# Two modulated blocks: convolution, squared-ReLU MLP, two attentions and gated FFN

A Trainium2 kernel in Tile, and a series of changes to it. Each change is traced through the code, then its result is given.

Activations are kept with features on the 128 partitions and 256 tokens on the free axis, and most are stored as a high and low float32r pair so that `mm` forms three products per weight block. `take` streams weights through four `wf` slots one block ahead, the Tensor engine accumulates into five `mm` and three `aux` PSUM slots, and the Scalar and Vector engines evict. The convolution loop runs 16 blocks, with 31 taps each on the Vector engine, on Pool after a first tap on the Scalar engine, or as diagonal matmuls, and `into_mean` gathers the layer-norm mean. Modulation vectors are computed by generator jobs that `step` advances between blocks at a set pace, and attention heads are generator stages that `advance` moves along. The scheduler orders every read after its write from the recorded accesses, and a tile waits at its first write for a free slot of its tag.

## The inputs

The reference program's inputs, by name, type and shape:

~~~text
x: float32 [1, 256, 2048]
c: float32 [1, 2048]
norm1_g: float32 [1, 2048]
norm2_g: float32 [1, 2048]
mod_w: float32 [1, 2048, 12288]
mod_b: float32 [1, 12288]
mlp_w1: float32 [1, 2048, 8192]
mlp_w2: float32 [1, 8192, 2048]
conv_w_in: float32 [1, 2048, 4096]
conv_b_in: float32 [1, 4096]
conv_dw_w: float32 [1, 31, 2048]
conv_dw_b: float32 [1, 2048]
conv_ln_g: float32 [1, 2048]
conv_ln_b: float32 [1, 2048]
conv_w_out: float32 [1, 2048, 2048]
conv_b_out: float32 [1, 2048]
moba_w_qkv: float32 [0, 2048, 6144]
moba_q_g: float32 [0, 128]
moba_k_g: float32 [0, 128]
moba_w_o: float32 [0, 2048, 2048]
fox_w_in: float32 [0, 2048, 8208]
fox_b_f: float32 [0, 16]
fox_q_g: float32 [0, 128]
fox_k_g: float32 [0, 128]
fox_w_o: float32 [0, 2048, 2048]
c_2: float32 [1, 2048]
w_ada_2: float32 [1, 2048, 12288]
b_ada_2: float32 [1, 12288]
norm1_w_2: float32 [1, 2048]
w_in_2: float32 [1, 2048, 8704]
q_norm_w_2: float32 [1, 128]
k_norm_w_2: float32 [1, 128]
nat_rpb_2: float32 [1, 8, 15, 31]
w_oa_2: float32 [1, 1024, 2048]
w_ob_2: float32 [1, 1024, 2048]
w_out_2: float32 [1, 2048, 2048]
norm2_w_2: float32 [1, 2048]
w_ffn_gate_2: float32 [1, 2048, 5632]
w_ffn_up_2: float32 [1, 2048, 5632]
w_ffn_down_2: float32 [1, 5632, 2048]
final_w_2: float32 [2048]
~~~

## The kernel

This version passes the check below.

~~~python
import math
from contextlib import ExitStack
import numpy as np
import concourse.bass as bass
import concourse.tile as tile
from concourse import mybir
F32 = mybir.dt.float32
F32R = mybir.dt.float32r
AF = mybir.ActivationFunctionType
ALU = mybir.AluOpType
AX = mybir.AxisListType
P = 128
D = 2048
KB = D // P
S = 256
HD = 128
GRID_W = 64
NA_ROWS = 8
NA_COLS = 16
CONV_W = 31
D_FF = 8192
D_FF2 = 5632
EPS = 1e-6
SCALE = HD ** -0.5
FF_GROUPS = (16, 14, 14)
AHEAD = 1
CONV_PACE = 0.9
ON_PE = (True, True, False)
LN_STEPS = 0
WOUT_PACE = 1.0
MLP_PACE = 0.62
MERGE_PACE = 1.9
FFN_PACE = 0.18
QKV_PACE = 0.1
NATIVE = (0, 3, 4, 7, 8, 10, 11, 12, 14, 15)
PE_CONV = (15,)
NDIAG = 20
NPROD = 4
LAG = 1
POOL_LAG = 50
POOL_CONV = (2, 6, 10)
QKV_ORDER = [8, 9, 10, 11, *range(8)] + [b + i for i in range(8) for b in (12, 20, 28)]
_VEC = [
    ("c", 16), ("c_2", 16), ("norm1_g", 16), ("norm2_g", 16), ("mod_b", 96),
    ("conv_b_in", 32), ("conv_dw_b", 16), ("conv_ln_g", 16), ("conv_ln_b", 16),
    ("conv_b_out", 16), ("norm1_w_2", 16), ("norm2_w_2", 16), ("b_ada_2", 96),
    ("final_w_2", 16), ("q_norm_w_2", 1), ("k_norm_w_2", 1), ("conv_dw_w", 16 * CONV_W),
]
VOFF = {}
_o = 0
for _n, _w in _VEC:
    VOFF[_n] = _o
    _o += _w
NVEC = _o
C_ID, C_COS, C_SIN, C_ROT, C_FLIP, C_MASK, NCONST = 0, 128, 384, 640, 768, 896, 960
class Builder:
    def __init__(self, ctx, tc, a):
        self.tc, self.nc, self.a = tc, tc.nc, a
        pool = lambda n, b, **k: ctx.enter_context(tc.tile_pool(name=n, bufs=b, **k))
        self.big = pool("big", 1)
        self.wp = pool("wp", 4)
        self.sp = pool("sp", 4)
        self.tp = pool("tp", 8)
        self.ps = pool("ps", 5, space=bass.MemoryType.PSUM)
        self.n = 0
        self.jobs = []
        self.rate = self.due = 0.0
        self.stages = []
        self.ndiag = 0
        self.plan, self.ahead = self.weights(), []
    def nm(self, s):
        self.n += 1
        return f"{s}_{self.n}"
    def t1(self, w=S):
        return self.tp.tile([P, w], F32, tag="t1", name=self.nm("t1"))
    def t2(self):
        return self.tp.tile([P, 2, S], F32, tag="t2", bufs=2, name=self.nm("t2"))
    def small(self, w=16):
        return self.tp.tile([P, w], F32, tag="sm", bufs=4, name=self.nm("sm"))
    def keep(self, shape, name):
        return self.big.tile(shape, F32, tag=name, name=name)
    def mmps(self):
        return self.ps.tile([P, 2 * S], F32, tag="mm", name=self.nm("mm"))
    def aux(self):
        return self.ps.tile([P, 2 * S], F32, tag="aux", bufs=3, name=self.nm("aux"))
    def vec(self, name, i=0, n=1):
        o = VOFF[name] + i
        return self.vecs[:, o:o + n]
    def split(self, hi, lo, src):
        self.nc.scalar.copy(hi, src)
        self.nc.vector.tensor_tensor(out=lo, in0=src, in1=hi, op=ALU.subtract)
    def weights(self):
        a = self.a
        out = []
        for j in range(16):
            out += [(a["conv_in"][16 + j], 16, j not in NATIVE), (a["conv_in"][j], 16)]
        out += [(a["conv_out"][j], 16) for j in range(16)]
        for g in range(4):
            out += [(a["w1"][g * 16 + j], 16) for j in range(16)]
            out += [(a["w2"][j][:, g * D:(g + 1) * D], 16) for j in range(16)]
        out += [(a["win"][b], 16) for b in QKV_ORDER]
        out += [(a["win"][b], 16) for b in (36, 52)]
        for j in range(16):
            if j < 15:
                out += [(a["win"][b + j + 1], 16) for b in (36, 52)]
            out.append((a["oab"][j], 16))
        out += [(a["wout"][j], 16) for j in range(16)]
        f0 = 0
        for n in FF_GROUPS:
            out += [((a["wg"] if j % 2 == 0 else a["wu"])[f0 + j // 2], 16) for j in range(2 * n)]
            out += [(a["wd"][j][:, f0 * P:(f0 + n) * P], n) for j in range(16)]
            f0 += n
        return out
    def take(self):
        while self.plan and len(self.ahead) <= AHEAD:
            self.ahead.append(self.load_w(*self.plan.pop(0)))
        return self.ahead.pop(0)
    def load_w(self, src, nk=16, parted=True):
        w = self.wp.tile([P, nk, P], F32, tag="wf", name=self.nm("wf"))
        self.nc.sync.dma_start(out=w, in_=src.rearrange("p (k c) -> p k c", c=P))
        if not parted:
            return w
        parts = []
        for k0 in range(0, nk, 8):
            n = min(8, nk - k0)
            wh = self.sp.tile([P, n, P], F32R, tag="wh", name=self.nm("wh"))
            wl = self.sp.tile([P, n, P], F32R, tag="wl", name=self.nm("wl"))
            self.split(wh, wl, w[:, k0:k0 + n, :])
            parts.append((wh, wl))
        return parts
    def mm(self, ps, w, k, x, first, last):
        wh, wl = w[k // 8]
        h, l = wh[:, k % 8, :], wl[:, k % 8, :]
        full = x.rearrange("p a t -> p (a t)")
        def main():
            self.nc.tensor.matmul(ps, lhsT=h, rhs=full, start=first, stop=last, skip_group_check=True)
        def corr():
            self.nc.tensor.matmul(ps[:, :S], lhsT=l, rhs=x[:, 0, :], start=False, stop=False, skip_group_check=True)
        if last:
            corr()
            main()
        else:
            main()
            corr()
    def mm_one(self, w, x, nk):
        ps = self.mmps()
        for k in range(nk):
            wh, wl = w[k // 8]
            h, l = wh[:, k % 8, :], wl[:, k % 8, :]
            for i, (a, b) in enumerate(((h, 0), (h, 1), (l, 0))):
                self.nc.tensor.matmul(ps[:, :S], lhsT=a, rhs=x[:, k, b], start=(k == 0 and i == 0),
                                      stop=(k == nk - 1 and i == 2))
        return ps
    def mm_group(self, ws, x, ks, xs=None):
        xs = xs or ks
        pss = [self.mmps() for _ in ws]
        for i, (k, kx) in enumerate(zip(ks, xs)):
            for ps, w in zip(pss, ws):
                self.mm(ps, w, k, x[:, kx], i == 0, i == len(ks) - 1)
        return pss
    def linear(self, n, x, nk, evict, step=None, lead=3):
        j = 0
        while j < n:
            g = lead if j == 0 else 1
            g = min(g, n - j)
            ws = [self.take() for i in range(g)]
            pss = self.mm_group(ws, x, list(range(nk)))
            for i in range(g):
                evict(j + i, pss[i])
                if step:
                    step()
            j += g
    def total(self, ps, bias=None, out=None):
        nc = self.nc
        tb = self.t1()
        s = self.t1() if out is None else out
        if bias is None:
            nc.scalar.copy(tb, ps[:, S:])
        else:
            nc.scalar.activation(tb, ps[:, S:], AF.Identity, bias=bias)
        nc.vector.tensor_tensor(out=s, in0=ps[:, :S], in1=tb, op=ALU.add)
        return s
    def mod_part(self, src, part, cvec, bias, out):
        nc = self.nc
        H = D // 2
        red = self.small()
        for half in range(2):
            acc = self.wp.tile([P, H], F32, tag="acc", bufs=1, name=self.nm("acc"))
            c0 = part * D + half * H
            for k in range(0, KB, 2):
                w = self.wp.tile([P, 2, H], F32, tag="wf", name=self.nm("wm"))
                nc.sync.dma_start(out=w, in_=src[k * P:(k + 2) * P, c0:c0 + H].rearrange("(k p) c -> p k c", p=P))
                for i in range(2):
                    if k + i == 0:
                        nc.vector.tensor_scalar_mul(acc, w[:, 0], cvec[:, 0:1])
                    else:
                        nc.vector.scalar_tensor_tensor(out=acc, in0=w[:, i], scalar=cvec[:, k + i:k + i + 1], in1=acc,
                                                       op0=ALU.mult, op1=ALU.add)
                yield
            for g in range(2):
                tr = self.aux()
                for j in range(4):
                    nc.tensor.transpose(tr[:, j * P:(j + 1) * P], acc[:, (4 * g + j) * P:(4 * g + j + 1) * P],
                                        self.ident)
                nc.vector.tensor_reduce(out=red[:, 8 * half + 4 * g:8 * half + 4 * g + 4],
                                        in_=tr.rearrange("p (j k) -> p j k", k=P), op=ALU.add, axis=AX.X)
        nc.vector.tensor_add(out=out, in0=red, in1=bias)
        yield
    def mod_part_pe(self, src, part, cpad, bias, out):
        nc = self.nc
        row = self.aux()
        for k in range(KB):
            w = self.wp.tile([P, D], F32, tag="wf", name=self.nm("wm"))
            nc.sync.dma_start(out=w, in_=src[k * P:(k + 1) * P, part * D:(part + 1) * D])
            for j in range(4):
                nc.tensor.matmul(row[32 * j:32 * j + 32, :], lhsT=cpad[:, k], rhs=w[:, j * 512:(j + 1) * 512],
                                 start=(k == 0), stop=(k == KB - 1), skip_group_check=True)
            yield
        rows = self.t2().rearrange("p a t -> p (a t)")
        nc.scalar.copy(rows, row)
        tr = self.aux()
        for b in range(4):
            nc.tensor.transpose(tr[:, b * P:(b + 1) * P], rows[:, b * P:(b + 1) * P], self.ident)
        nc.vector.tensor_tensor(out=out.rearrange("p (j b) -> p j b", j=4),
                                in0=tr.rearrange("p (b j c) -> p j b c", b=4, j=4)[:, :, :, 0],
                                in1=bias.rearrange("p (j b) -> p j b", j=4), op=ALU.add)
        yield
    def run(self, gen):
        for _ in gen:
            pass
    def pace(self, rate, wait=0):
        self.rate, self.due = rate, -wait * rate
    def step(self, n=None):
        self.due += self.rate if n is None else n
        while self.due >= 1 and self.jobs:
            self.due -= 1
            while self.jobs:
                try:
                    next(self.jobs[0])
                    break
                except StopIteration:
                    self.jobs.pop(0)
        if not self.jobs:
            self.due = 0.0
    def flush(self):
        while self.jobs:
            self.step(1)
    def advance(self):
        for g in list(self.stages):
            try:
                next(g)
            except StopIteration:
                self.stages.remove(g)
    def rstd(self, ps, out=None):
        nc = self.nc
        v, y, t = self.t1(), self.t1(), self.t1()
        nc.scalar.activation(y, ps, AF.Abs_reciprocal_sqrt, bias=self.eps)
        nc.vector.tensor_scalar_add(v, ps, EPS)
        nc.vector.tensor_tensor(out=t, in0=y, in1=y, op=ALU.mult)
        nc.vector.scalar_tensor_tensor(out=t, in0=t, scalar=-0.5, in1=v, op0=ALU.mult, op1=ALU.mult)
        r = self.t1() if out is None else out
        nc.vector.scalar_tensor_tensor(out=r, in0=t, scalar=1.5, in1=y, op0=ALU.add, op1=ALU.mult)
        return r
    def warm_rsqrt(self, src):
        d = self.small(1)
        self.nc.scalar.activation(d, src, AF.Abs_reciprocal_sqrt, scale=0.0, bias=self.eps)
    def square_sum(self, ps, src, j):
        nc = self.nc
        if j == 0:
            self.sqs = self.tp.tile([P, S], F32, tag="sqs", bufs=1, name=self.nm("sqs"))
            nc.scalar.activation(self.sqs, src, AF.Square)
            return
        sq = self.t1()
        nc.scalar.activation(sq, src, AF.Square)
        if j < KB - 1:
            nc.vector.tensor_tensor(out=self.sqs, in0=self.sqs, in1=sq, op=ALU.add)
        if j == KB - 2:
            nc.tensor.matmul(ps, lhsT=self.ones_d, rhs=self.sqs, start=True, stop=False)
        if j == KB - 1:
            nc.tensor.matmul(ps, lhsT=self.ones_d, rhs=sq, start=False, stop=True)
    def sq_into(self, ps, src, first, last, ones=None):
        sq = self.t1()
        self.nc.scalar.activation(sq, src, AF.Square)
        self.nc.tensor.matmul(ps, lhsT=self.ones_d if ones is None else ones, rhs=sq, start=first, stop=last)
    def norm_to(self, dst, ps, a, b):
        nc = self.nc
        r = self.rstd(ps)
        for kb in range(KB):
            h = self.t1()
            nc.vector.scalar_tensor_tensor(out=h, in0=self.x[:, kb], scalar=a[:, kb:kb + 1], in1=r,
                                           op0=ALU.mult, op1=ALU.mult)
            nc.scalar.activation(dst[:, kb, 0], h, AF.Identity, bias=b[:, kb:kb + 1])
            nc.vector.scalar_tensor_tensor(out=dst[:, kb, 1], in0=h, scalar=b[:, kb:kb + 1], in1=dst[:, kb, 0],
                                           op0=ALU.add, op1=ALU.subtract)
    def gain(self, name, sc, g):
        t = self.keep([P, 16], name)
        self.nc.vector.scalar_tensor_tensor(out=t, in0=sc, scalar=1.0, in1=g, op0=ALU.add, op1=ALU.mult)
        return t
    def actHL(self, tag):
        return self.big.tile([P, KB, 2, S], F32R, tag=tag, name=self.nm(tag))
    def head_norm_rope(self, q, w):
        nc = self.nc
        ps = self.aux()
        self.sq_into(ps[:, :S], q, True, True, ones=self.ones_h)
        r = self.rstd(ps[:, :S])
        nc.vector.scalar_tensor_tensor(out=q, in0=q, scalar=w, in1=r, op0=ALU.mult, op1=ALU.mult)
        yield
        yield
        rot = self.aux()
        nc.tensor.matmul(rot[:, :S], lhsT=self.rot, rhs=q, start=True, stop=True)
        ta, tb = self.t1(), self.t1()
        nc.vector.tensor_tensor(out=ta, in0=q, in1=self.cos, op=ALU.mult)
        nc.vector.tensor_tensor(out=tb, in0=rot[:, :S], in1=self.sin, op=ALU.mult)
        nc.vector.tensor_tensor(out=q, in0=ta, in1=tb, op=ALU.add)
    def tokens_first(self, v, out):
        nc = self.nc
        tr = self.aux()
        for kb in range(2):
            nc.tensor.transpose(tr[:, kb * P:(kb + 1) * P], v[:, kb * P:(kb + 1) * P], self.ident)
        nc.scalar.copy(out, tr[:, :S])
    def attend(self, q, k, v, dst, bias=None):
        nc = self.nc
        sc = self.aux()
        for b in range(2):
            nc.tensor.matmul(sc[:, b * S:(b + 1) * S], lhsT=q[:, b * P:(b + 1) * P], rhs=k,
                             start=(b == 0), stop=(b == 1), skip_group_check=True)
        p = self.t2()
        m, l = self.small(2), self.small(2)
        if bias is None:
            src = sc.rearrange("p (b k) -> p b k", b=2)
            scale = SCALE
        else:
            src = p
            scale = 1.0
            for b in range(2):
                nc.vector.scalar_tensor_tensor(out=p[:, b], in0=sc[:, b * S:(b + 1) * S], scalar=SCALE, in1=bias[b],
                                               op0=ALU.mult, op1=ALU.add)
        nc.vector.tensor_reduce(out=m, in_=src, op=ALU.max, axis=AX.X)
        nc.vector.tensor_scalar_mul(m, m, -scale)
        for b in range(2):
            nc.scalar.activation(p[:, b], src[:, b], AF.Exp, scale=scale, bias=m[:, b:b + 1],
                                 accum_out=l[:, b:b + 1])
        nc.vector.reciprocal(l, l)
        for b in range(2):
            nc.vector.tensor_scalar_mul(p[:, b], p[:, b], l[:, b:b + 1])
        yield
        yield
        tr = self.aux()
        for kb in range(2):
            for b in range(2):
                nc.tensor.transpose(tr[:, kb * S + b * P:kb * S + (b + 1) * P], p[:, b, kb * P:(kb + 1) * P], self.ident)
        pt = self.t2()
        nc.scalar.copy(pt.rearrange("p a t -> p (a t)"), tr)
        yield
        o = self.aux()
        for kb in range(2):
            nc.tensor.matmul(o[:, :S], lhsT=v[:, kb * P:(kb + 1) * P], rhs=pt[:, kb], start=(kb == 0), stop=(kb == 1))
        self.split(dst[:, 0], dst[:, 1], o[:, :S])
    def build(self):
        nc, a = self.nc, self.a
        vecs = self.vecs = self.keep([P, NVEC], "vecs")
        const = self.keep([P, NCONST], "const")
        late_v, late_c = VOFF["conv_dw_w"], C_ID + P
        nc.sync.dma_start(out=vecs[:, :late_v], in_=a["vecs"][:, :late_v])
        nc.sync.dma_start(out=const[:, :late_c], in_=a["const"][:, :late_c])
        self.cos, self.sin = const[:, C_COS:C_COS + S], const[:, C_SIN:C_SIN + S]
        self.rot, self.flip = const[:, C_ROT:C_ROT + P], const[:, C_FLIP:C_FLIP + P]
        self.ident = const[:, C_ID:C_ID + P]
        mask = const[:, C_MASK:C_MASK + GRID_W]
        self.ones_d = self.keep([P, P], "ones_d")
        nc.vector.memset(self.ones_d, 1.0 / D)
        self.eps = self.keep([P, 1], "eps")
        nc.vector.memset(self.eps, EPS)
        self.ones_h = self.keep([P, P], "ones_h")
        nc.vector.memset(self.ones_h, 1.0 / HD)
        x = self.x = self.keep([P, KB, S], "x")
        nc.sync.dma_start(out=x, in_=a["xT"].rearrange("p (k t) -> p k t", t=S))
        sc = self.keep([P, 32], "silu_c")
        nc.scalar.activation(sc, vecs[:, 0:32], AF.Silu)
        mods = self.keep([P, 192], "mods")
        mod = lambda b, i: mods[:, b * 96 + i * 16:b * 96 + (i + 1) * 16]
        co = self.big.tile([P, KB * S + KB * 32 + NDIAG * P + NPROD * S], F32, tag="m", name="co")
        d0 = KB * S + KB * 32
        diag = co[:, d0:d0 + NDIAG * P].rearrange("p (n c) -> p n c", c=P)
        prods = co[:, d0 + NDIAG * P:].rearrange("p (n t) -> p n t", t=S)
        cpad = co[:, KB * S:KB * S + KB * 32].rearrange("p (k c) -> p k c", c=32)
        co = co[:, :KB * S].rearrange("p (k t) -> p k t", t=S)
        nc.vector.memset(cpad, 0.0)
        nc.vector.tensor_copy(cpad[:, :, 0:1], sc[:, 0:16].unsqueeze(2))
        def mod_job_pe(i):
            return self.mod_part_pe(a["mod_w"], i, cpad, self.vec("mod_b", i * 16, 16), mod(0, i))
        def mod_job(b, i):
            return self.mod_part(a["mod_w"] if b == 0 else a["w_ada"], i, sc[:, b * 16:(b + 1) * 16],
                                 self.vec("mod_b" if b == 0 else "b_ada_2", i * 16, 16), mod(b, i))
        SH1, SC1, G1, SH2, SC2, G2 = range(6)
        st = self.aux()
        for kb in range(KB):
            self.square_sum(st[:, :S], x[:, kb], kb)
        xn = self.big.tile([P, KB, S], F32, tag="uHL", name="xn")
        r = self.rstd(st[:, :S])
        for kb in range(KB):
            nc.vector.tensor_tensor(out=xn[:, kb], in0=x[:, kb], in1=r, op=ALU.mult)
        self.run(mod_job_pe(SC1))
        self.run(mod_job_pe(SH1))
        nc.sync.dma_start(out=vecs[:, late_v:], in_=a["vecs"][:, late_v:])
        nc.sync.dma_start(out=const[:, late_c:], in_=a["const"][:, late_c:])
        a1 = self.gain("a1", mod(0, SC1), self.vec("norm1_g", 0, 16))
        h = self.actHL("hHL")
        for kb in range(KB):
            nc.scalar.activation(xn[:, kb], xn[:, kb], AF.Identity, scale=a1[:, kb:kb + 1],
                                 bias=mod(0, SH1)[:, kb:kb + 1])
            self.split(h[:, kb, 0], h[:, kb, 1], xn[:, kb])
        self.jobs = [mod_job_pe(i) if pe else mod_job(0, i) for i, pe in zip((G1, SC2, SH2), ON_PE)]
        self.pace(CONV_PACE)
        mean = self.aux()
        late, summed = [], []
        def into_mean(now):
            for due, i in [t for t in late if t[0] <= now]:
                late.remove((due, i))
                nc.tensor.matmul(mean[:, :S], lhsT=self.ones_d, rhs=co[:, i], start=not summed,
                                 stop=(len(summed) == KB - 1))
                summed.append(i)
        def conv_block(i, u):
            dst = co[:, i]
            w = lambda j: self.vec("conv_dw_w", i * CONV_W + j)
            if i in PE_CONV:
                acc = self.mmps()
                for j in range(CONV_W - 1, -1, -1):
                    s = CONV_W - 1 - j
                    d = diag[:, self.ndiag % NDIAG]
                    self.ndiag += 1
                    nc.scalar.activation(d, self.ident, AF.Identity, scale=w(j))
                    nc.tensor.matmul(acc[:, s:S], lhsT=d, rhs=u[:, :S - s], start=(s == 0), stop=(j == 0),
                                     skip_group_check=True)
                nc.scalar.activation(dst, acc[:, :S], AF.Identity, bias=self.vec("conv_dw_b", i))
                return
            if i in POOL_CONV:
                nc.scalar.activation(dst, u, AF.Identity, scale=w(CONV_W - 1), bias=self.vec("conv_dw_b", i))
                for j in range(CONV_W - 2, -1, -1):
                    s = CONV_W - 1 - j
                    pr = prods[:, j % NPROD, :S - s]
                    nc.gpsimd.tensor_scalar_mul(pr, u[:, :S - s], w(j))
                    nc.gpsimd.tensor_tensor(out=dst[:, s:], in0=dst[:, s:], in1=pr, op=ALU.add)
                return
            acc = self.mmps()[:, :S]
            nc.vector.tensor_scalar_mul(acc, u, w(CONV_W - 1))
            for j in range(CONV_W - 2, -1, -1):
                s = CONV_W - 1 - j
                nc.vector.scalar_tensor_tensor(out=acc[:, s:], in0=u[:, :S - s], scalar=w(j), in1=acc[:, s:],
                                               op0=ALU.mult, op1=ALU.add)
            nc.scalar.activation(dst, acc, AF.Identity, bias=self.vec("conv_dw_b", i))
        for i in range(KB):
            sg = self.t1()
            if i in NATIVE:
                w = self.take()
                ps = self.mmps()
                for k in range(KB):
                    nc.tensor.matmul(ps[:, :S], lhsT=w[:, k], rhs=xn[:, k], start=(k == 0), stop=(k == KB - 1))
                nc.scalar.activation(sg, ps[:, :S], AF.Sigmoid, bias=self.vec("conv_b_in", i + 16))
            else:
                s = self.total(self.mm_group([self.take()], h, list(range(KB)))[0])
                nc.scalar.activation(sg, s, AF.Sigmoid, bias=self.vec("conv_b_in", i + 16))
            self.step()
            ps = self.mm_one(self.take(), h, KB)
            u = self.tp.tile([P, S], F32, tag="u", bufs=4, name=self.nm("u"))
            nc.vector.scalar_tensor_tensor(out=u, in0=ps[:, :S], scalar=self.vec("conv_b_in", i), in1=sg,
                                           op0=ALU.add, op1=ALU.mult)
            self.step()
            conv_block(i, u)
            late.append((i + (POOL_LAG if i in POOL_CONV else LAG), i))
            into_mean(i)
        into_mean(99)
        self.warm_rsqrt(sg[:, 0:1])
        var = self.aux()
        for kb in range(KB):
            nc.vector.tensor_tensor(out=co[:, kb], in0=co[:, kb], in1=mean[:, :S], op=ALU.subtract)
            self.sq_into(var[:, :S], co[:, kb], kb == 0, kb == KB - 1)
        r = self.rstd(var[:, :S])
        while len(self.jobs) > 1:
            self.step(1)
        self.step(LN_STEPS)
        self.pace(WOUT_PACE)
        s = self.actHL("uHL")
        for kb in range(KB):
            nc.vector.tensor_tensor(out=co[:, kb], in0=co[:, kb], in1=r, op=ALU.mult)
            t = self.t1()
            nc.scalar.activation(t, co[:, kb], AF.Silu, scale=self.vec("conv_ln_g", kb),
                                 bias=self.vec("conv_ln_b", kb))
            self.split(s[:, kb, 0], s[:, kb, 1], t)
        def residual(j, ps, g, stat=None, part=None):
            if stat is not None and j == KB - 1:
                src = x[:, j]
                if part is not None:
                    src = part[:, j]
                    nc.vector.scalar_tensor_tensor(out=src, in0=src, scalar=g[:, j:j + 1], in1=x[:, j],
                                                   op0=ALU.mult, op1=ALU.add)
                t = self.t1()
                nc.vector.scalar_tensor_tensor(out=t, in0=ps[:, S:], scalar=g[:, j:j + 1], in1=src,
                                               op0=ALU.mult, op1=ALU.add)
                nc.vector.scalar_tensor_tensor(out=x[:, j], in0=ps[:, :S], scalar=g[:, j:j + 1], in1=t,
                                               op0=ALU.mult, op1=ALU.add)
                self.square_sum(stat, x[:, j], j)
                return
            t = self.total(ps)
            if part is not None:
                nc.vector.tensor_tensor(out=t, in0=t, in1=part[:, j], op=ALU.add)
            nc.vector.scalar_tensor_tensor(out=x[:, j], in0=t, scalar=g[:, j:j + 1], in1=x[:, j],
                                           op0=ALU.mult, op1=ALU.add)
            if stat is not None:
                self.square_sum(stat, x[:, j], j)
        def partial(j, ps, part, first):
            if first:
                self.total(ps, out=part[:, j])
            else:
                t = self.total(ps)
                nc.vector.tensor_tensor(out=part[:, j], in0=part[:, j], in1=t, op=ALU.add)
        g1 = self.keep([P, 16], "g1")
        nc.vector.tensor_scalar_add(g1, mod(0, G1), 1.0)
        st = self.aux()
        for j in range(16):
            ps = self.mm_one(self.take(), s, KB)
            t = self.t1()
            nc.scalar.activation(t, ps[:, :S], AF.Identity, bias=self.vec("conv_b_out", j))
            nc.vector.scalar_tensor_tensor(out=x[:, j], in0=t, scalar=g1[:, j:j + 1], in1=x[:, j],
                                           op0=ALU.mult, op1=ALU.add)
            self.square_sum(st[:, :S], x[:, j], j)
            self.step()
        self.flush()
        a2 = self.gain("a2", mod(0, SC2), self.vec("norm2_g", 0, 16))
        h = self.actHL("hHL")
        self.norm_to(h, st[:, :S], a2, mod(0, SH2))
        self.jobs = [mod_job(0, G2)] + [mod_job(1, i) for i in (SC1, SH1, G1)]
        self.pace(MLP_PACE, 4)
        g2 = self.keep([P, 16], "g2")
        st = self.aux()
        ya = self.big.tile([P, KB, S], F32, tag="m", name="ya1")
        for g in range(4):
            u = self.actHL("uHL")
            def ev_up(j, ps, u=u):
                t, r, v = self.total(ps), self.t1(), self.t1()
                nc.scalar.activation(r, t, AF.Relu)
                nc.scalar.activation(v, r, AF.Square)
                self.split(u[:, j, 0], u[:, j, 1], v)
            self.linear(16, h, KB, ev_up, step=self.step,
                        lead=3 if g == 0 else 1)
            if g < 3:
                self.linear(16, u, KB, lambda j, ps, g=g: partial(j, ps, ya, g == 0), step=self.step, lead=1)
            else:
                self.flush()
                nc.vector.tensor_scalar_add(g2, mod(0, G2), 1.0)
                self.linear(16, u, KB, lambda j, ps: residual(j, ps, g2, st[:, :S], ya), lead=1)
        self.flush()
        a3 = self.gain("a3", mod(1, SC1), self.vec("norm1_w_2", 0, 16))
        h = self.actHL("hHL")
        self.norm_to(h, st[:, :S], a3, mod(1, SH1))
        NB = 8 * 6 * GRID_W
        att = self.big.tile([P, NB + 19 * S], F32, tag="m", name="att")
        bias = att[:, :NB].rearrange("p (h i c) -> p h i c", h=8, i=6)
        rows = att[:, NB:].rearrange("p (n t) -> p n t", t=S)
        kv, qg, vr = rows[:, 0:4], rows[:, 4:12], rows[:, 16:19]
        qk = rows[:, 12:16].rearrange("p (i n) t -> p i n t", n=2)
        rpb = a["rpb"]
        def build_bias():
            for hh in range(8):
                raw = self.t2().rearrange("p a t -> p (a t)")[:, :6 * GRID_W]
                for rl in range(2):
                    src = bass.AP(tensor=rpb.tensor, offset=(hh * 15 + 5 - rl) * 127, ap=[[1, 64], [127, 6], [1, 64]])
                    nc.sync.dma_start(out=raw[rl * 64:(rl + 1) * 64].rearrange("p (i c) -> p i c", i=6), in_=src)
                yield
                ps = self.aux()
                nc.tensor.matmul(ps[:, :6 * GRID_W], lhsT=self.flip, rhs=raw, start=True, stop=True)
                nc.vector.tensor_tensor(out=bias[:, hh], in0=ps[:, :6 * GRID_W].rearrange("p (i c) -> p i c", i=6),
                                        in1=mask.unsqueeze(1).to_broadcast([P, 6, GRID_W]), op=ALU.add)
        y = self.actHL("uHL")
        self.stages = [build_bias()]
        def value(t, out):
            self.tokens_first(t, out)
            yield
        def gqa(i):
            yield from self.attend(qg[:, i], kv[:, i // 4], kv[:, 2 + i // 4], y[:, i])
        def nat(t, i):
            v = vr[:, i % 3]
            self.tokens_first(t, v)
            bb = bias[:, i].rearrange("p i c -> p (i c)")
            yield from self.attend(qk[:, i % 2, 0], qk[:, i % 2, 1], v, y[:, 8 + i],
                                   bias=(bb[:, 2 * GRID_W:6 * GRID_W], bb[:, :4 * GRID_W]))
        def ev_qkv(j, ps):
            blk = QKV_ORDER[j]
            new = None
            if blk < 10:
                t = qg[:, blk] if blk < 8 else kv[:, blk - 8]
                self.total(ps, out=t)
                new = self.head_norm_rope(t, self.vec("q_norm_w_2" if blk < 8 else "k_norm_w_2"))
            elif blk < 12:
                new = value(self.total(ps), kv[:, blk - 8])
            elif blk < 28:
                n, i = (blk - 12) // 8, (blk - 12) % 8
                self.total(ps, out=qk[:, i % 2, n])
                if n:
                    new = gqa(i)
            else:
                new = nat(self.total(ps), blk - 28)
            self.advance()
            if new is not None:
                self.stages.append(new)
        self.jobs = [mod_job(1, SC2), mod_job(1, SH2)]
        self.pace(QKV_PACE)
        self.linear(len(QKV_ORDER), h, KB, ev_qkv, step=self.step)
        m = self.actHL("m")
        def gates(j):
            out = []
            for b in (36 + j, 52 + j):
                g = self.t1()
                nc.scalar.activation(g, self.total(self.mm_group([self.take()], h, list(range(16)))[0]),
                                     AF.Sigmoid)
                out.append(g)
                self.advance()
            return out
        nxt = gates(0)
        for j in range(16):
            sa, sb = nxt
            if j < 15:
                nxt = gates(j + 1)
            while self.stages:
                self.advance()
            w = self.take()
            oa = self.total(self.mm_group([w], y, list(range(8)))[0])
            nc.vector.tensor_tensor(out=sa, in0=sa, in1=oa, op=ALU.mult)
            ob = self.total(self.mm_group([w], y, list(range(8, 16)))[0])
            nc.vector.tensor_tensor(out=sb, in0=sb, in1=ob, op=ALU.mult)
            nc.vector.tensor_tensor(out=sa, in0=sa, in1=sb, op=ALU.add)
            self.split(m[:, j, 0], m[:, j, 1], sa)
            self.step(MERGE_PACE)
        self.flush()
        self.warm_rsqrt(sb[:, 0:1])
        st = self.aux()
        self.linear(16, m, KB,
                    lambda j, ps: residual(j, ps, mod(1, G1), st[:, :S]), lead=1)
        a4 = self.gain("a4", mod(1, SC2), self.vec("norm2_w_2", 0, 16))
        h = self.actHL("hHL")
        self.norm_to(h, st[:, :S], a4, mod(1, SH2))
        self.jobs = [mod_job(1, G2)]
        self.pace(FFN_PACE, 4)
        st = self.aux()
        ya = self.big.tile([P, KB, S], F32, tag="m", name="ya2")
        f0 = 0
        for gi, n in enumerate(FF_GROUPS):
            u = self.actHL("uHL")
            tmp = {}
            def ev_ff(j, ps, u=u, tmp=tmp):
                t = self.total(ps)
                if j % 2 == 0:
                    g = self.t1()
                    nc.scalar.activation(g, t, AF.Silu)
                    tmp[j] = g
                else:
                    g = tmp.pop(j - 1)
                    v = self.t1()
                    nc.vector.tensor_tensor(out=v, in0=t, in1=g, op=ALU.mult)
                    self.split(u[:, j // 2, 0], u[:, j // 2, 1], v)
            self.linear(2 * n, h, KB, ev_ff,
                        step=self.step, lead=3 if gi == 0 else 1)
            if gi < 2:
                self.linear(16, u, n, lambda j, ps, gi=gi: partial(j, ps, ya, gi == 0), step=self.step, lead=1)
            else:
                self.flush()
                self.warm_rsqrt(u[:, n - 1, 0, 0:1])
                def ev_last(j, ps):
                    residual(j, ps, mod(1, G2), st[:, :S], ya)
                    if j < KB - 1:
                        nc.scalar.activation(ya[:, j], x[:, j], AF.Identity, scale=self.vec("final_w_2", j))
                self.linear(16, u, n, ev_last, lead=1)
            f0 += n
        r = self.rstd(st[:, :S])
        out = a["out"].rearrange("p (k t) -> p k t", t=S)
        k0 = 0
        for n in (4, 4, 4, 2, 2):
            for kb in range(k0, k0 + n):
                if kb < KB - 1:
                    nc.vector.tensor_tensor(out=ya[:, kb], in0=ya[:, kb], in1=r, op=ALU.mult)
                else:
                    nc.vector.scalar_tensor_tensor(out=ya[:, kb], in0=x[:, kb], scalar=self.vec("final_w_2", kb),
                                                   in1=r, op0=ALU.mult, op1=ALU.mult)
            nc.sync.dma_start(out=out[:, k0:k0 + n], in_=ya[:, k0:k0 + n])
            k0 += n
def _constants():
    f = np.float32
    t = np.arange(S)
    inv = (f(10000.0) ** (-np.arange(0, 64, 2, dtype=f) / f(64))).astype(f)
    ang = np.concatenate([(t // GRID_W).astype(f)[:, None] * inv, (t % GRID_W).astype(f)[:, None] * inv], axis=1)
    c = np.zeros((P, NCONST), f)
    c[:, C_COS:C_COS + S] = np.repeat(np.cos(ang).T, 2, axis=0)
    c[:, C_SIN:C_SIN + S] = np.repeat(np.sin(ang).T, 2, axis=0)
    for i in range(HD // 2):
        c[2 * i + 1, C_ROT + 2 * i] = -1.0
        c[2 * i, C_ROT + 2 * i + 1] = 1.0
    for r in range(2):
        for i in range(GRID_W):
            c[r * GRID_W + GRID_W - 1 - i, C_FLIP + r * GRID_W + i] = 1.0
    c[:, C_ID:C_ID + P] = np.eye(P, dtype=f)
    col = np.arange(P) % GRID_W
    cs = np.clip(col - NA_COLS // 2, 0, GRID_W - NA_COLS)[:, None]
    kc = np.arange(GRID_W)[None]
    c[:, C_MASK:C_MASK + GRID_W] = np.where((kc >= cs) & (kc < cs + NA_COLS), 0.0, -1e30)
    return c
def _blocks(w):
    k, n = w.shape
    return np.ascontiguousarray(w.reshape(k // P, P, n // P, P).transpose(2, 1, 0, 3)).reshape(n // P, P, k)
def _layout(i):
    i = {k: np.asarray(v) for k, v in i.items()}
    cols = []
    for name, w in _VEC:
        v = i[name]
        if name == "conv_dw_w":
            v = v[0].reshape(CONV_W, KB, P).transpose(2, 1, 0).reshape(P, -1)
        else:
            v = v.reshape(w, P).T
        cols.append(v)
    return {
        "vecs": np.ascontiguousarray(np.concatenate(cols, axis=1)),
        "const": _constants(),
        "xT": np.ascontiguousarray(i["x"][0].reshape(S, KB, P).transpose(2, 1, 0)).reshape(P, KB * S),
        "rpb": np.pad(i["nat_rpb_2"][0], ((0, 0), (0, 0), (48, 48))),
        "mod_w": np.ascontiguousarray(i["mod_w"][0]),
        "w_ada": np.ascontiguousarray(i["w_ada_2"][0]),
        "conv_in": _blocks(i["conv_w_in"][0]),
        "conv_out": _blocks(i["conv_w_out"][0]),
        "w1": _blocks(i["mlp_w1"][0]),
        "w2": _blocks(i["mlp_w2"][0]),
        "win": _blocks(i["w_in_2"][0]),
        "oab": np.concatenate([_blocks(i["w_oa_2"][0]), _blocks(i["w_ob_2"][0])], axis=2),
        "wout": _blocks(i["w_out_2"][0]),
        "wg": _blocks(i["w_ffn_gate_2"][0]),
        "wu": _blocks(i["w_ffn_up_2"][0]),
        "wd": _blocks(i["w_ffn_down_2"][0]),
    }
def kernel(**inputs):
    import concourse.bacc as bacc
    from concourse.bass_utils import run_bass_kernel_spmd
    arrays = _layout(inputs)
    nc = bacc.Bacc("TRN2", target_bir_lowering=False, num_devices=1)
    a = {}
    for name, arr in arrays.items():
        a[name] = nc.dram_tensor(f"in_{name}_dram", arr.shape, mybir.dt.from_np(arr.dtype), kind="ExternalInput").ap()
    a["out"] = nc.dram_tensor("out_0_dram", (P, KB * S), F32, kind="ExternalOutput").ap()
    with tile.TileContext(nc) as tc, ExitStack() as ctx:
        Builder(ctx, tc, a).build()
    r = run_bass_kernel_spmd(nc, [{f"in_{n}_dram": v for n, v in arrays.items()}], core_ids=[0])
    o = np.asarray(r.results[0]["out_0_dram"])
    return np.ascontiguousarray(o.reshape(P, KB, S).transpose(2, 1, 0)).reshape(1, S, D)
~~~

## The check

Each version is built for the chip and then run in the instruction-level simulator with its race detector on. The run must end, and the outputs must be finite and agree with the reference within bounds. A version can fail by a data race (a PSUM bank conflict among them), a semaphore race, a deadlock, NaN or inf, wrong values, a read of memory that it has not written, or a refusal by the build. The simulator fills memory that was never written with NaN and refuses most reads of bytes that still belong to an earlier tile. Tile gives a tile its slot at its first write; tiles of one tag take their slots in the order in which the code first writes them, while other ready work may be reordered; a deadlock over slots is found when the kernel is built.

## Change 1, to the kernel above

~~~diff
--- before.py
+++ after.py
@@ -32,13 +32,12 @@
 MERGE_PACE = 1.9
 FFN_PACE = 0.18
 QKV_PACE = 0.1
-NATIVE = (0, 3, 4, 7, 8, 10, 11, 12, 14, 15)
+NATIVE = (0, 4, 8, 12)
 PE_CONV = (15,)
-NDIAG = 20
-NPROD = 4
+NDIAG = 28
 LAG = 1
-POOL_LAG = 50
-POOL_CONV = (2, 6, 10)
+POOL_LAG = 3
+POOL_CONV = (2, 5, 8, 11)
 QKV_ORDER = [8, 9, 10, 11, *range(8)] + [b + i for i in range(8) for b in (12, 20, 28)]
 _VEC = [
     ("c", 16), ("c_2", 16), ("norm1_g", 16), ("norm2_g", 16), ("mod_b", 96),
@@ -379,10 +378,8 @@
         nc.scalar.activation(sc, vecs[:, 0:32], AF.Silu)
         mods = self.keep([P, 192], "mods")
         mod = lambda b, i: mods[:, b * 96 + i * 16:b * 96 + (i + 1) * 16]
-        co = self.big.tile([P, KB * S + KB * 32 + NDIAG * P + NPROD * S], F32, tag="m", name="co")
-        d0 = KB * S + KB * 32
-        diag = co[:, d0:d0 + NDIAG * P].rearrange("p (n c) -> p n c", c=P)
-        prods = co[:, d0 + NDIAG * P:].rearrange("p (n t) -> p n t", t=S)
+        co = self.big.tile([P, KB * S + KB * 32 + NDIAG * P], F32, tag="m", name="co")
+        diag = co[:, KB * S + KB * 32:].rearrange("p (n c) -> p n c", c=P)
         cpad = co[:, KB * S:KB * S + KB * 32].rearrange("p (k c) -> p k c", c=32)
         co = co[:, :KB * S].rearrange("p (k t) -> p k t", t=S)
         nc.vector.memset(cpad, 0.0)
@@ -435,20 +432,18 @@
                 nc.scalar.activation(dst, acc[:, :S], AF.Identity, bias=self.vec("conv_dw_b", i))
                 return
             if i in POOL_CONV:
-                nc.scalar.activation(dst, u, AF.Identity, scale=w(CONV_W - 1), bias=self.vec("conv_dw_b", i))
-                for j in range(CONV_W - 2, -1, -1):
-                    s = CONV_W - 1 - j
-                    pr = prods[:, j % NPROD, :S - s]
-                    nc.gpsimd.tensor_scalar_mul(pr, u[:, :S - s], w(j))
-                    nc.gpsimd.tensor_tensor(out=dst[:, s:], in0=dst[:, s:], in1=pr, op=ALU.add)
-                return
-            acc = self.mmps()[:, :S]
-            nc.vector.tensor_scalar_mul(acc, u, w(CONV_W - 1))
+                eng, acc = nc.gpsimd, dst
+                eng.tensor_scalar(out=acc, in0=u, scalar1=w(CONV_W - 1), scalar2=self.vec("conv_dw_b", i),
+                                  op0=ALU.mult, op1=ALU.add)
+            else:
+                eng, acc = nc.vector, self.mmps()[:, :S]
+                eng.tensor_scalar_mul(acc, u, w(CONV_W - 1))
             for j in range(CONV_W - 2, -1, -1):
                 s = CONV_W - 1 - j
-                nc.vector.scalar_tensor_tensor(out=acc[:, s:], in0=u[:, :S - s], scalar=w(j), in1=acc[:, s:],
-                                               op0=ALU.mult, op1=ALU.add)
-            nc.scalar.activation(dst, acc, AF.Identity, bias=self.vec("conv_dw_b", i))
+                eng.scalar_tensor_tensor(out=acc[:, s:], in0=u[:, :S - s], scalar=w(j), in1=acc[:, s:],
+                                         op0=ALU.mult, op1=ALU.add)
+            if i not in POOL_CONV:
+                nc.scalar.activation(dst, acc, AF.Identity, bias=self.vec("conv_dw_b", i))
         for i in range(KB):
             sg = self.t1()
             if i in NATIVE:
@@ -469,7 +464,7 @@
             conv_block(i, u)
             late.append((i + (POOL_LAG if i in POOL_CONV else LAG), i))
             into_mean(i)
-        into_mean(99)
+        into_mean(KB + 9)
         self.warm_rsqrt(sg[:, 0:1])
         var = self.aux()
         for kb in range(KB):
@@ -612,7 +607,7 @@
             for b in (36 + j, 52 + j):
                 g = self.t1()
                 nc.scalar.activation(g, self.total(self.mm_group([self.take()], h, list(range(16)))[0]),
-                                     AF.Sigmoid)
+                                     AF.Tanh, scale=0.5)
                 out.append(g)
                 self.advance()
             return out
@@ -625,11 +620,13 @@
                 self.advance()
             w = self.take()
             oa = self.total(self.mm_group([w], y, list(range(8)))[0])
-            nc.vector.tensor_tensor(out=sa, in0=sa, in1=oa, op=ALU.mult)
+            nc.vector.scalar_tensor_tensor(out=sa, in0=sa, scalar=1.0, in1=oa, op0=ALU.add, op1=ALU.mult)
             ob = self.total(self.mm_group([w], y, list(range(8, 16)))[0])
-            nc.vector.tensor_tensor(out=sb, in0=sb, in1=ob, op=ALU.mult)
+            nc.vector.scalar_tensor_tensor(out=sb, in0=sb, scalar=1.0, in1=ob, op0=ALU.add, op1=ALU.mult)
             nc.vector.tensor_tensor(out=sa, in0=sa, in1=sb, op=ALU.add)
-            self.split(m[:, j, 0], m[:, j, 1], sa)
+            nc.scalar.mul(m[:, j, 0], sa, 0.5)
+            nc.vector.scalar_tensor_tensor(out=m[:, j, 1], in0=sa, scalar=0.5, in1=m[:, j, 0],
+                                           op0=ALU.mult, op1=ALU.subtract)
             self.step(MERGE_PACE)
         self.flush()
         self.warm_rsqrt(sb[:, 0:1])
~~~

This change replaces the Pool multiply-add pairs and `prods` with fused `eng.scalar_tensor_tensor` taps, resets `NATIVE`, `NDIAG`, `POOL_CONV` and `POOL_LAG`, and rewrites the gates with `AF.Tanh`. Two things are to be checked: whether `nc.gpsimd` can execute each instruction that `conv_block` gives it on `dst`, and whether `into_mean` adds all sixteen blocks to `mean` exactly once, each after it is complete.

`POOL_CONV` is (2, 5, 8, 11), so blocks 0 and 1 take `eng, acc = nc.vector, self.mmps()[:, :S]` and block 2 is the first to take `eng, acc = nc.gpsimd, dst`. Its `dst` is `co[:, 2]` in SBUF, so Pool is kept out of PSUM. `eng.tensor_scalar` streams one tensor, `u`, with two per-partition scalars, a form close to the `tensor_scalar_mul` that the kernel above runs on Pool.

The next call, at `j` = 29 and `s` = 1, is `eng.scalar_tensor_tensor(out=acc[:, s:], in0=u[:, :S - s], scalar=w(j), in1=acc[:, s:],` with `eng` still `nc.gpsimd`. It combines a per-partition scalar and two tensors in one instruction, and only the Vector engine has that instruction. Pool cannot be given it, so construction stops at this tap.

Due numbers in `late` are `i` + 1, or `i` + 3 for Pool blocks; the largest are 16 and 14, below `KB + 9` = 25. `late.remove` takes each block once, giving sixteen matmuls, each reading `co[:, i]` behind its writers. `mean` is sound, but the program is refused in block 2.

Verdict: the build refuses it.

Result: the version was refused by the build.

~~~text
ValueError: I-838: Engine Pool is invalid for TensorScalarPtr instruction. Must be DVE. A scalar_tensor_tensor runs only on the Vector engine (DVE), and the compiler refuses the program. Use nc.vector.scalar_tensor_tensor
  line 744, in kernel: Builder(ctx, tc, a).build()
  line 464, in build: conv_block(i, u)
  line 443, in conv_block: eng.scalar_tensor_tensor(out=acc[:, s:], in0=u[:, :S - s], scalar=w(j), in1=acc[:, s:],
~~~

## Change 2, to the kernel above

~~~diff
--- before.py
+++ after.py
@@ -24,7 +24,7 @@
 SCALE = HD ** -0.5
 FF_GROUPS = (16, 14, 14)
 AHEAD = 1
-CONV_PACE = 0.9
+CONV_PACE = 0.95
 ON_PE = (True, True, False)
 LN_STEPS = 0
 WOUT_PACE = 1.0
@@ -32,13 +32,12 @@
 MERGE_PACE = 1.9
 FFN_PACE = 0.18
 QKV_PACE = 0.1
-NATIVE = (0, 3, 4, 7, 8, 10, 11, 12, 14, 15)
+NATIVE = (0, 4, 8, 12)
 PE_CONV = (15,)
-NDIAG = 20
-NPROD = 4
-LAG = 1
-POOL_LAG = 50
-POOL_CONV = (2, 6, 10)
+NDIAG = 28
+LAG = 2
+POOL_LAG = 3
+POOL_CONV = (2, 5, 8, 11)
 QKV_ORDER = [8, 9, 10, 11, *range(8)] + [b + i for i in range(8) for b in (12, 20, 28)]
 _VEC = [
     ("c", 16), ("c_2", 16), ("norm1_g", 16), ("norm2_g", 16), ("mod_b", 96),
@@ -379,10 +378,8 @@
         nc.scalar.activation(sc, vecs[:, 0:32], AF.Silu)
         mods = self.keep([P, 192], "mods")
         mod = lambda b, i: mods[:, b * 96 + i * 16:b * 96 + (i + 1) * 16]
-        co = self.big.tile([P, KB * S + KB * 32 + NDIAG * P + NPROD * S], F32, tag="m", name="co")
-        d0 = KB * S + KB * 32
-        diag = co[:, d0:d0 + NDIAG * P].rearrange("p (n c) -> p n c", c=P)
-        prods = co[:, d0 + NDIAG * P:].rearrange("p (n t) -> p n t", t=S)
+        co = self.big.tile([P, KB * S + KB * 32 + NDIAG * P], F32, tag="m", name="co")
+        diag = co[:, KB * S + KB * 32:].rearrange("p (n c) -> p n c", c=P)
         cpad = co[:, KB * S:KB * S + KB * 32].rearrange("p (k c) -> p k c", c=32)
         co = co[:, :KB * S].rearrange("p (k t) -> p k t", t=S)
         nc.vector.memset(cpad, 0.0)
@@ -435,20 +432,18 @@
                 nc.scalar.activation(dst, acc[:, :S], AF.Identity, bias=self.vec("conv_dw_b", i))
                 return
             if i in POOL_CONV:
-                nc.scalar.activation(dst, u, AF.Identity, scale=w(CONV_W - 1), bias=self.vec("conv_dw_b", i))
-                for j in range(CONV_W - 2, -1, -1):
-                    s = CONV_W - 1 - j
-                    pr = prods[:, j % NPROD, :S - s]
-                    nc.gpsimd.tensor_scalar_mul(pr, u[:, :S - s], w(j))
-                    nc.gpsimd.tensor_tensor(out=dst[:, s:], in0=dst[:, s:], in1=pr, op=ALU.add)
-                return
-            acc = self.mmps()[:, :S]
-            nc.vector.tensor_scalar_mul(acc, u, w(CONV_W - 1))
+                eng, acc = nc.gpsimd, dst
+                eng.tensor_scalar(out=acc, in0=u, scalar1=w(CONV_W - 1), scalar2=self.vec("conv_dw_b", i),
+                                  op0=ALU.mult, op1=ALU.add)
+            else:
+                eng, acc = nc.vector, self.mmps()[:, :S]
+                eng.tensor_scalar_mul(acc, u, w(CONV_W - 1))
             for j in range(CONV_W - 2, -1, -1):
                 s = CONV_W - 1 - j
-                nc.vector.scalar_tensor_tensor(out=acc[:, s:], in0=u[:, :S - s], scalar=w(j), in1=acc[:, s:],
-                                               op0=ALU.mult, op1=ALU.add)
-            nc.scalar.activation(dst, acc, AF.Identity, bias=self.vec("conv_dw_b", i))
+                eng.scalar_tensor_tensor(out=acc[:, s:], in0=u[:, :S - s], scalar=w(j), in1=acc[:, s:],
+                                         op0=ALU.mult, op1=ALU.add)
+            if i not in POOL_CONV:
+                nc.scalar.activation(dst, acc, AF.Identity, bias=self.vec("conv_dw_b", i))
         for i in range(KB):
             sg = self.t1()
             if i in NATIVE:
@@ -469,7 +464,7 @@
             conv_block(i, u)
             late.append((i + (POOL_LAG if i in POOL_CONV else LAG), i))
             into_mean(i)
-        into_mean(99)
+        into_mean(KB + 9)
         self.warm_rsqrt(sg[:, 0:1])
         var = self.aux()
         for kb in range(KB):
@@ -612,7 +607,7 @@
             for b in (36 + j, 52 + j):
                 g = self.t1()
                 nc.scalar.activation(g, self.total(self.mm_group([self.take()], h, list(range(16)))[0]),
-                                     AF.Sigmoid)
+                                     AF.Tanh, scale=0.5)
                 out.append(g)
                 self.advance()
             return out
@@ -625,11 +620,13 @@
                 self.advance()
             w = self.take()
             oa = self.total(self.mm_group([w], y, list(range(8)))[0])
-            nc.vector.tensor_tensor(out=sa, in0=sa, in1=oa, op=ALU.mult)
+            nc.vector.scalar_tensor_tensor(out=sa, in0=sa, scalar=1.0, in1=oa, op0=ALU.add, op1=ALU.mult)
             ob = self.total(self.mm_group([w], y, list(range(8, 16)))[0])
-            nc.vector.tensor_tensor(out=sb, in0=sb, in1=ob, op=ALU.mult)
+            nc.vector.scalar_tensor_tensor(out=sb, in0=sb, scalar=1.0, in1=ob, op0=ALU.add, op1=ALU.mult)
             nc.vector.tensor_tensor(out=sa, in0=sa, in1=sb, op=ALU.add)
-            self.split(m[:, j, 0], m[:, j, 1], sa)
+            nc.scalar.mul(m[:, j, 0], sa, 0.5)
+            nc.vector.scalar_tensor_tensor(out=m[:, j, 1], in0=sa, scalar=0.5, in1=m[:, j, 0],
+                                           op0=ALU.mult, op1=ALU.subtract)
             self.step(MERGE_PACE)
         self.flush()
         self.warm_rsqrt(sb[:, 0:1])
~~~

This change issues the Pool convolution as fused `eng.scalar_tensor_tensor` taps without `prods`, alters `NATIVE`, `NDIAG`, `POOL_CONV`, `CONV_PACE` and both lags, and expresses the gates through `AF.Tanh`. Two things are to be checked: whether `m` still holds the sigmoid-gated sum as a matching high and low pair, and whether the build accepts every operation that `conv_block` places on `nc.gpsimd`.

`gates` now returns tanh(z/2), and tanh(z/2) + 1 is twice sigmoid(z). The two `scalar_tensor_tensor` calls with `scalar=1.0` multiply that by `oa` and `ob` on `nc.vector`, so after the addition `sa` holds twice the gated sum. `nc.scalar.mul(m[:, j, 0], sa, 0.5)` stores the high part, and the following call stores 0.5·`sa` less that same `m[:, j, 0]`. The pair matches.

In `conv_block`, blocks 0 and 1 are outside `POOL_CONV` = (2, 5, 8, 11) and run with `eng` as `nc.vector`. Block 2 sets `eng, acc = nc.gpsimd, dst`. Its `eng.tensor_scalar` has one tensor input and two per-partition scalars, and its operands all lie in SBUF, which Pool reaches.

The loop then opens with `j` = 29, `s` = 1 and calls `eng.scalar_tensor_tensor(` on Pool, with `u[:, :S - s]` and `acc[:, s:]` as two tensors beside the scalar `w(j)`. That fused instruction belongs to the Vector engine alone. The first of block 2's thirty fused taps is therefore refused, long before the sound gates are built.

Verdict: the build refuses it.

Result: the version was refused by the build.

~~~text
ValueError: I-837: Engine Pool is invalid for TensorScalarPtr instruction. Must be DVE. A scalar_tensor_tensor runs only on the Vector engine (DVE), and the compiler refuses the program. Use nc.vector.scalar_tensor_tensor
  line 744, in kernel: Builder(ctx, tc, a).build()
  line 464, in build: conv_block(i, u)
  line 443, in conv_block: eng.scalar_tensor_tensor(out=acc[:, s:], in0=u[:, :S - s], scalar=w(j), in1=acc[:, s:],
~~~

## Change 3, to the kernel above

~~~diff
--- before.py
+++ after.py
@@ -24,7 +24,7 @@
 SCALE = HD ** -0.5
 FF_GROUPS = (16, 14, 14)
 AHEAD = 1
-CONV_PACE = 0.9
+CONV_PACE = 0.95
 ON_PE = (True, True, False)
 LN_STEPS = 0
 WOUT_PACE = 1.0
@@ -612,7 +612,7 @@
             for b in (36 + j, 52 + j):
                 g = self.t1()
                 nc.scalar.activation(g, self.total(self.mm_group([self.take()], h, list(range(16)))[0]),
-                                     AF.Sigmoid)
+                                     AF.Tanh, scale=0.5)
                 out.append(g)
                 self.advance()
             return out
@@ -625,11 +625,13 @@
                 self.advance()
             w = self.take()
             oa = self.total(self.mm_group([w], y, list(range(8)))[0])
-            nc.vector.tensor_tensor(out=sa, in0=sa, in1=oa, op=ALU.mult)
+            nc.vector.scalar_tensor_tensor(out=sa, in0=sa, scalar=1.0, in1=oa, op0=ALU.add, op1=ALU.mult)
             ob = self.total(self.mm_group([w], y, list(range(8, 16)))[0])
-            nc.vector.tensor_tensor(out=sb, in0=sb, in1=ob, op=ALU.mult)
+            nc.vector.scalar_tensor_tensor(out=sb, in0=sb, scalar=1.0, in1=ob, op0=ALU.add, op1=ALU.mult)
             nc.vector.tensor_tensor(out=sa, in0=sa, in1=sb, op=ALU.add)
-            self.split(m[:, j, 0], m[:, j, 1], sa)
+            nc.scalar.mul(m[:, j, 0], sa, 0.5)
+            nc.vector.scalar_tensor_tensor(out=m[:, j, 1], in0=sa, scalar=0.5, in1=m[:, j, 0],
+                                           op0=ALU.mult, op1=ALU.subtract)
             self.step(MERGE_PACE)
         self.flush()
         self.warm_rsqrt(sb[:, 0:1])
~~~

This change computes the merge gates as `AF.Tanh` of half the input, folds the added one and the factor 0.5 into the merge arithmetic, and raises `CONV_PACE` to 0.95. Two things are to be checked: whether `m[:, j, 0]` plus `m[:, j, 1]` equals the sigmoid-gated sum, and whether the `aux` slots suffice for `mean`, `var` and the `mod_part_pe` tiles at the new pace.

`gates` stores tanh(0.5·z), because an activation computes func(scale·in). Since tanh(z/2) + 1 = 2·sigmoid(z), the two Vector calls with `scalar=1.0` leave 2·sigmoid·`oa` in `sa` and 2·sigmoid·`ob` in `sb`. After the sum, `nc.scalar.mul(m[:, j, 0], sa, 0.5)` writes the high part, and the next call subtracts that stored value from 0.5·`sa`. One factor 0.5 meets one factor 2, and low is what high left, as in `split`.

The loop calls `step` 32 times; 32 × 0.95 = 30.4 gives 30 advances. A `mod_part_pe` job takes 17, so `G1` is done and `SC2` stands after `k` = 12 with `row` open. Around `G1`'s end the three `aux` slots hold `mean`, `row` and `tr`.

`into_mean(99)` exceeds the Pool due numbers 52, 56 and 60, so `mean` closes with 16 matmuls. `var` then takes the third slot beside `mean` and `SC2`'s `row`. `SC2`'s `tr` is written in `while len(self.jobs) > 1:`, after the last reads of `mean` and `var`; those reads need no `tr`, so a slot frees.

Verdict: it passes the check.

Result: the version passed the check.

## Change 4, on top of change 3

~~~diff
--- before.py
+++ after.py
@@ -24,7 +24,7 @@
 SCALE = HD ** -0.5
 FF_GROUPS = (16, 14, 14)
 AHEAD = 1
-CONV_PACE = 0.95
+CONV_PACE = 0.9
 ON_PE = (True, True, False)
 LN_STEPS = 0
 WOUT_PACE = 1.0
@@ -433,22 +433,15 @@
                     nc.tensor.matmul(acc[:, s:S], lhsT=d, rhs=u[:, :S - s], start=(s == 0), stop=(j == 0),
                                      skip_group_check=True)
                 nc.scalar.activation(dst, acc[:, :S], AF.Identity, bias=self.vec("conv_dw_b", i))
+                nc.tensor.matmul(mean[:, :S], lhsT=self.ones_d, rhs=dst, start=(i == 0), stop=(i == KB - 1))
                 return
-            if i in POOL_CONV:
-                nc.scalar.activation(dst, u, AF.Identity, scale=w(CONV_W - 1), bias=self.vec("conv_dw_b", i))
-                for j in range(CONV_W - 2, -1, -1):
-                    s = CONV_W - 1 - j
-                    pr = prods[:, j % NPROD, :S - s]
-                    nc.gpsimd.tensor_scalar_mul(pr, u[:, :S - s], w(j))
-                    nc.gpsimd.tensor_tensor(out=dst[:, s:], in0=dst[:, s:], in1=pr, op=ALU.add)
-                return
-            acc = self.mmps()[:, :S]
-            nc.vector.tensor_scalar_mul(acc, u, w(CONV_W - 1))
+            nc.vector.tensor_scalar(out=dst, in0=u, scalar1=w(CONV_W - 1), scalar2=self.vec("conv_dw_b", i),
+                                    op0=ALU.mult, op1=ALU.add)
             for j in range(CONV_W - 2, -1, -1):
                 s = CONV_W - 1 - j
-                nc.vector.scalar_tensor_tensor(out=acc[:, s:], in0=u[:, :S - s], scalar=w(j), in1=acc[:, s:],
+                nc.vector.scalar_tensor_tensor(out=dst[:, s:], in0=u[:, :S - s], scalar=w(j), in1=dst[:, s:],
                                                op0=ALU.mult, op1=ALU.add)
-            nc.scalar.activation(dst, acc, AF.Identity, bias=self.vec("conv_dw_b", i))
+            nc.tensor.matmul(mean[:, :S], lhsT=self.ones_d, rhs=dst, start=(i == 0), stop=(i == KB - 1))
         for i in range(KB):
             sg = self.t1()
             if i in NATIVE:
@@ -461,25 +454,21 @@
                 s = self.total(self.mm_group([self.take()], h, list(range(KB)))[0])
                 nc.scalar.activation(sg, s, AF.Sigmoid, bias=self.vec("conv_b_in", i + 16))
             self.step()
-            ps = self.mm_one(self.take(), h, KB)
-            u = self.tp.tile([P, S], F32, tag="u", bufs=4, name=self.nm("u"))
-            nc.vector.scalar_tensor_tensor(out=u, in0=ps[:, :S], scalar=self.vec("conv_b_in", i), in1=sg,
-                                           op0=ALU.add, op1=ALU.mult)
+            ps = self.mm_group([self.take()], h, list(range(KB)))[0]
+            s = self.total(ps, bias=self.vec("conv_b_in", i))
+            u = self.tp.tile([P, S], F32, tag="u", bufs=2, name=self.nm("u"))
+            nc.vector.tensor_tensor(out=u, in0=s, in1=sg, op=ALU.mult)
             self.step()
             conv_block(i, u)
-            late.append((i + (POOL_LAG if i in POOL_CONV else LAG), i))
-            into_mean(i)
-        into_mean(99)
         self.warm_rsqrt(sg[:, 0:1])
+        mu = self.t1()
+        nc.scalar.copy(mu, mean[:, :S])
         var = self.aux()
         for kb in range(KB):
-            nc.vector.tensor_tensor(out=co[:, kb], in0=co[:, kb], in1=mean[:, :S], op=ALU.subtract)
-            self.sq_into(var[:, :S], co[:, kb], kb == 0, kb == KB - 1)
+            nc.vector.tensor_tensor(out=co[:, kb], in0=co[:, kb], in1=mu, op=ALU.subtract)
+            self.square_sum(var[:, :S], co[:, kb], kb)
         r = self.rstd(var[:, :S])
-        while len(self.jobs) > 1:
-            self.step(1)
-        self.step(LN_STEPS)
-        self.pace(WOUT_PACE)
+        self.flush()
         s = self.actHL("uHL")
         for kb in range(KB):
             nc.vector.tensor_tensor(out=co[:, kb], in0=co[:, kb], in1=r, op=ALU.mult)
~~~

This change runs every convolution block except `PE_CONV` on the Vector engine in `co`, accumulates `mean` inside `conv_block`, uses `square_sum` for `var`, cuts `u` to two buffers, and flushes all jobs before `conv_out`. Two things are to be checked: whether the `mean` matmuls form one complete sixteen-block group, and whether the slots of `u`, `t1` and `aux` are always released in time for their next first write.

`conv_block` is called for `i` = 0 to 15, and each path through it issues one `mean` matmul. Blocks 0 to 14 do so after their Vector taps; block 15, the only member of `PE_CONV`, does so before its `return`. `start=(i == 0)` opens the group, `stop=(i == KB - 1)` closes it, and each matmul reads `dst` after the taps or the activation that complete it. `nc.scalar.copy(mu, mean[:, :S])` follows the sixteenth matmul, so the group is whole.

`u` of block `i` is last read by that block's own taps, and `u` of block `i` + 2 is its slot's next writer, so two buffers suffice. `mu` keeps one of eight `t1` slots through sixteen subtractions; the fifteen `sq` tiles use the other seven, each freed by its addition into `sqs` or, for the last, its matmul.

At pace 0.9 the 32 `step` calls give 28 advances: 17 for `G1`, 11 for `SC2`, whose `row` stays open. `mean` is freed by the copy into `mu`, and `var` by `rstd` before `self.flush()`. The flushed `tr` tiles therefore find `aux` slots.

Verdict: it passes the check.

Result: the version passed the check.

## Change 5, on top of change 4

~~~diff
--- before.py
+++ after.py
@@ -601,7 +601,7 @@
             for b in (36 + j, 52 + j):
                 g = self.t1()
                 nc.scalar.activation(g, self.total(self.mm_group([self.take()], h, list(range(16)))[0]),
-                                     AF.Tanh, scale=0.5)
+                                     AF.Sigmoid)
                 out.append(g)
                 self.advance()
             return out
@@ -614,13 +614,11 @@
                 self.advance()
             w = self.take()
             oa = self.total(self.mm_group([w], y, list(range(8)))[0])
-            nc.vector.scalar_tensor_tensor(out=sa, in0=sa, scalar=1.0, in1=oa, op0=ALU.add, op1=ALU.mult)
+            nc.vector.tensor_tensor(out=sa, in0=sa, in1=oa, op=ALU.mult)
             ob = self.total(self.mm_group([w], y, list(range(8, 16)))[0])
-            nc.vector.scalar_tensor_tensor(out=sb, in0=sb, scalar=1.0, in1=ob, op0=ALU.add, op1=ALU.mult)
+            nc.vector.tensor_tensor(out=sb, in0=sb, in1=ob, op=ALU.mult)
             nc.vector.tensor_tensor(out=sa, in0=sa, in1=sb, op=ALU.add)
-            nc.scalar.mul(m[:, j, 0], sa, 0.5)
-            nc.vector.scalar_tensor_tensor(out=m[:, j, 1], in0=sa, scalar=0.5, in1=m[:, j, 0],
-                                           op0=ALU.mult, op1=ALU.subtract)
+            self.split(m[:, j, 0], m[:, j, 1], sa)
             self.step(MERGE_PACE)
         self.flush()
         self.warm_rsqrt(sb[:, 0:1])
~~~

This change returns the merge gates from `AF.Tanh` with scale 0.5 to `AF.Sigmoid`, and returns the merge to plain products followed by `self.split` into `m`. Two things are to be checked: whether the gates and the merge arithmetic agree on scale and offset at every use of `sa` and `sb`, and whether all reads of `att` precede the first write of `m` in their shared slot.

`gates` fills each `g` with sigmoid of its total, unscaled, for blocks 36 + `j` and 52 + `j`. Each pair leaves through `nxt` and is used once: `sa` times `oa`, `sb` times `ob`, then their sum. No added one and no 0.5 is left in the merge, so offset and scale agree. `self.split(m[:, j, 0], m[:, j, 1], sa)` copies `sa` as the high part and subtracts that copy for the low part. `warm_rsqrt(sb[:, 0:1])` uses `scale=0.0`, so it ignores which gate `sb` held.

`att` and `m` share the single `m` slot: 3072 + 19 × 256 = 7936 floats against 16 × 2 × 256 = 8192. `m = self.actHL("m")` writes nothing; the first write is the `split` at `j` = 0. Every reader of `att` is a stage that `ev_qkv` appends, and the last call of `ev_qkv` is in the `linear` before.

The last stage, `nat` of head 7, needs four `next` calls, and `gates(0)` and `gates(1)` supply two each. `while self.stages:` then holds the merge until the list is empty. Every `att` read is recorded ahead of that `split`, which waits for the slot.

Verdict: it passes the check.

Result: the version passed the check.
